# A change to a kernel

A Trainium2 kernel in Tile for eight cores. Each change is traced through the code before it is run; then its result is given, and at the end why.

## The inputs

From the reference program:

~~~python
D_MODEL = 1024
BATCH = 1
SEQ = 1024
DEPTH = 2
N_MIXERS = 2
N_SSD_LAYERS = (DEPTH + 1) // 2
N_CONV_LAYERS = DEPTH // 2
NORM_EPS = 1e-5
ADA_MODS = 6
SSD_EXPAND = 2
SSD_D_INNER = SSD_EXPAND * D_MODEL
SSD_HEAD_DIM = 64
SSD_N_HEADS = SSD_D_INNER // SSD_HEAD_DIM
SSD_N_GROUPS = 4
SSD_HEADS_PER_GROUP = SSD_N_HEADS // SSD_N_GROUPS
SSD_D_STATE = 128
SSD_CONV_K = 4
SSD_CHUNK = 128
SSD_CONV_DIM = SSD_D_INNER + 2 * SSD_N_GROUPS * SSD_D_STATE
SSD_IN_DIM = SSD_D_INNER + SSD_CONV_DIM + SSD_N_HEADS
DT_MIN = 1e-3
DT_MAX = 1e-1
SC_WIDTH = D_MODEL
SC_CONV_K = 3
D_FF = 4 * D_MODEL
kernel_name = "hybrid_ssd_shortconv_adaln_trunk"
~~~

The reference program's inputs, by name, type and shape, before any split over the cores:

~~~text
x: bfloat16 [1, 1024, 1024]
c: bfloat16 [1, 1024]
ada_w: bfloat16 [2, 1024, 6144]
ada_b: bfloat16 [2, 6144]
mix_norm_w: bfloat16 [2, 1024]
mlp_norm_w: bfloat16 [2, 1024]
mlp_up: bfloat16 [2, 1024, 4096]
mlp_down: bfloat16 [2, 4096, 1024]
ssd_in_w: bfloat16 [1, 1024, 5152]
ssd_conv_w: bfloat16 [1, 4, 3072]
ssd_conv_b: bfloat16 [1, 3072]
ssd_dt_bias: bfloat16 [1, 32]
ssd_A_log: bfloat16 [1, 32]
ssd_D: bfloat16 [1, 32]
ssd_norm_w: bfloat16 [1, 2048]
ssd_out_w: bfloat16 [1, 2048, 1024]
sc_in_w: bfloat16 [1, 1024, 3072]
sc_conv_w: bfloat16 [1, 3, 1024]
sc_out_w: bfloat16 [1, 1024, 1024]
final_norm_w: bfloat16 [1024]
~~~

## The kernel

This version passes the check below.

~~~python
import ml_dtypes
import numpy as np
import concourse.bass as bass
import concourse.tile as tile
from concourse import mybir
W8 = ("core_a", "core_b", "hbm")
BF = mybir.dt.bfloat16
F32 = mybir.dt.float32
ACT = mybir.ActivationFunctionType
OP = mybir.AluOpType
GROUPS = [list(range(8))]
NT = 256
NCH = 4
EPS = 1e-5
def input_shard_spec():
    return {
        "x": (None, None, W8),
        "mix_norm_w": (None, W8),
        "mlp_norm_w": (None, W8),
        "final_norm_w": (W8,),
        "mlp_up": (None, None, W8),
        "mlp_down": (None, W8, None),
        "ssd_norm_w": (None, W8),
        "ssd_out_w": (None, W8, None),
        "sc_conv_w": (None, None, W8),
        "sc_out_w": (None, W8, None),
    }
def kernel(tc, ins, outs):
    nc = tc.nc
    V, S, T, G = nc.vector, nc.scalar, nc.tensor, nc.gpsimd
    out = outs[0]
    eye = np.eye(128, dtype=np.float32)
    tri_np = np.triu(np.ones((128, 128), np.float32))
    consts_np = np.concatenate([eye, tri_np], axis=1).astype(ml_dtypes.bfloat16)
    sel_np = np.zeros((8, 8, 128), np.float32)
    for r in range(8):
        sel_np[r, 2 * (r // 2) : 2 * (r // 2) + 2, :] = 1.0
    sel_np = sel_np.reshape(64, 128).astype(ml_dtypes.bfloat16)
    consts_d = nc.inline_tensor(consts_np, name="consts_c")
    sel_d = nc.inline_tensor(sel_np, name="sel_c")
    pid = nc.partition_id()
    grp = pid // 2
    from contextlib import ExitStack
    with ExitStack() as st:
        pw = st.enter_context(tc.sbuf_pool(name="w", bufs=1))
        pk = st.enter_context(tc.sbuf_pool(name="wk", bufs=2))
        pp = st.enter_context(tc.psum_pool(name="ps", bufs=1))
        def mm_ps(name="mm"):
            return pp.tile([128, 512], F32, name=name, tag="mm", bufs=4)
        def st_ps(shape=(128, 512), dt=F32):
            return pp.tile(list(shape), dt, name="stp", tag="st", bufs=4)
        S.preload_act_table_set("natural_log_exp_and_others")
        consts = pw.tile([128, 256], BF, name="consts")
        ident, tri = consts[:, 0:128], consts[:, 128:256]
        prow = pw.tile([50, 128], BF, name="prow")
        xt = pw.tile([128, 8, 128], BF, name="xt")
        pb = pw.tile([128, 12], BF, name="pb")
        sel = pw.tile([8, 128], BF, name="sel")
        ada = [None] * 12
        w_in = pw.tile([128, 8, 772], BF, name="w_in")
        w_out = pw.tile([128, 2, 1024], BF, name="w_out")
        w_up = [pw.tile([128, 8, 512], BF, name=f"w_up{l}") for l in range(2)]
        w_dn = [pw.tile([128, 4, 1024], BF, name=f"w_dn{l}") for l in range(2)]
        w_sc = pw.tile([128, 8, 384], BF, name="w_sc")
        w_so = pw.tile([128, 1024], BF, name="w_so")
        def load_ada(l, m):
            ada[6 * l + m] = pw.tile([128, 8, 128], BF, name="ada", bufs=6)
            return nc.sync.dma_start(
                out=ada[6 * l + m][:],
                in_=ins["ada_w"][l, :, bass.ds(pid * 128 + 1024 * m, 128)].rearrange(
                    "(k p) f -> p k f", p=128
                ),
            )
        D = nc.scalar.dma_start
        D(out=consts[:], in_=consts_d[:, :])
        D(out=xt[:], in_=ins["x"][0].rearrange("(k p) f -> p k f", p=128))
        D(out=prow[42:50, :], in_=ins["c"][0].rearrange("(k p) -> k p", p=128))
        D(out=prow[12:14, :], in_=ins["mix_norm_w"][:, :])
        D(out=prow[14:16, :], in_=ins["mlp_norm_w"][:, :])
        D(out=prow[16:17, :], in_=ins["final_norm_w"][:].rearrange("(o f) -> o f", o=1))
        D(out=prow[17:19, :], in_=ins["ssd_norm_w"][0].rearrange("(o f) -> o f", f=128))
        D(out=prow[39:42, :], in_=ins["sc_conv_w"][0])
        DS = nc.sync.dma_start
        DS(
            out=prow[0:12, :],
            in_=ins["ada_b"].rearrange("l (m d) -> (l m) d", d=1024)[:, bass.ds(pid * 128, 128)],
        )
        load_ada(0, 1)
        load_ada(0, 0)
        cb = ins["ssd_conv_b"]
        DS(out=prow[19:21, :], in_=cb[0, bass.ds(pid * 256, 256)].rearrange("(o f) -> o f", f=128))
        cbc = cb[0, 2048:3072].rearrange("(t d) -> t d", d=512)
        DS(out=prow[21:23, :], in_=cbc[:, bass.ds(grp * 128, 128)])
        cw = ins["ssd_conv_w"][0]
        for k in range(4):
            DS(
                out=prow[23 + 2 * k : 25 + 2 * k, :],
                in_=cw[k, bass.ds(pid * 256, 256)].rearrange("(o f) -> o f", f=128),
            )
            DS(
                out=prow[31 + 2 * k : 33 + 2 * k, :],
                in_=cw[k, 2048:3072].rearrange("(t d) -> t d", d=512)[:, bass.ds(grp * 128, 128)],
            )
        for i, nm in enumerate(("ssd_dt_bias", "ssd_A_log", "ssd_D")):
            DS(
                out=pb[:, 4 * i : 4 * i + 4],
                in_=ins[nm][0, bass.ds(pid * 4, 4)].partition_broadcast(128),
            )
        DS(out=sel[:], in_=sel_d[bass.ds(pid * 8, 8), :])
        wi = ins["ssd_in_w"][0].rearrange("(k p) f -> p k f", p=128)
        DS(out=w_in[:, :, 256:512], in_=wi[:, :, bass.ds(pid * 256 + 2048, 256)])
        DS(out=w_in[:, :, 512:640], in_=wi[:, :, bass.ds(grp * 128 + 4096, 128)])
        DS(out=w_in[:, :, 640:768], in_=wi[:, :, bass.ds(grp * 128 + 4608, 128)])
        DS(out=w_in[:, :, 768:772], in_=wi[:, :, bass.ds(pid * 4 + 5120, 4)])
        DS(out=w_in[:, :, 0:256], in_=wi[:, :, bass.ds(pid * 256, 256)])
        late = []
        late.append(DS(out=w_out[:], in_=ins["ssd_out_w"][0].rearrange("(k p) f -> p k f", p=128)))
        late.append(load_ada(0, 2))
        late.append(load_ada(0, 4))
        late.append(load_ada(0, 3))
        late.append(DS(out=w_up[0][:], in_=ins["mlp_up"][0].rearrange("(k p) f -> p k f", p=128)))
        late.append(DS(out=w_dn[0][:], in_=ins["mlp_down"][0].rearrange("(k p) f -> p k f", p=128)))
        late.append(load_ada(0, 5))
        late2 = []
        late2.append(load_ada(1, 1))
        late2.append(load_ada(1, 0))
        wsc = ins["sc_in_w"][0].rearrange("(k p) f -> p k f", p=128)
        for j in range(3):
            late2.append(
                DS(out=w_sc[:, :, 128 * j : 128 * j + 128], in_=wsc[:, :, bass.ds(pid * 128 + 1024 * j, 128)])
            )
        late2.append(DS(out=w_so[:], in_=ins["sc_out_w"][0]))
        for m in (2, 4, 3):
            late2.append(load_ada(1, m))
        late2.append(DS(out=w_up[1][:], in_=ins["mlp_up"][1].rearrange("(k p) f -> p k f", p=128)))
        late2.append(DS(out=w_dn[1][:], in_=ins["mlp_down"][1].rearrange("(k p) f -> p k f", p=128)))
        late2.append(load_ada(1, 5))
        ones = pw.tile([128, 128], BF, name="ones")
        V.memset(ones[:], 1.0)
        epst = pw.tile([128, 1], F32, name="epst")
        V.memset(epst[:], EPS)
        xres = [pw.tile([128, NT], F32, name=f"xres{c}") for c in range(NCH)]
        for c in range(NCH):
            ps = st_ps((128, NT), BF)
            for t in range(2):
                T.transpose(ps[:, 128 * t : 128 * t + 128], xt[:, 2 * c + t, :], ident)
            V.tensor_copy(xres[c][:], ps[:])
        P = pw.tile([128, 50], F32, name="P")
        psp = st_ps((128, 50), BF)
        T.transpose(psp[:, 0:50], prow[0:50, :], ident[0:50, 0:50])
        V.tensor_copy(P[:], psp[:])
        csil = pw.tile([128, 8], BF, name="csil")
        ce = pw.tile([128, 8], F32, name="ce")
        S.activation(ce[:], P[:, 42:50], ACT.Exp, scale=-1.0)
        V.tensor_scalar_min(ce[:], ce[:], 1e18)
        S.activation(ce[:], ce[:], ACT.Ln, bias=1.0)
        S.activation(ce[:], ce[:], ACT.Exp, scale=-1.0)
        V.tensor_tensor(csil[:], ce[:], P[:, 42:50], OP.mult)
        mod = pw.tile([128, 12], F32, name="mod")
        aff = pw.tile([128, 4], F32, name="aff")
        def do_mod(l, m):
            i = 6 * l + m
            ps = st_ps((128, 1))
            for k in range(8):
                T.matmul(ps[:, 0:1], ada[i][:, k, :], csil[:, k : k + 1], start=k == 0, stop=k == 7)
            V.tensor_tensor(mod[:, i : i + 1], ps[:, 0:1], P[:, i : i + 1], OP.add)
            if m in (1, 4):
                j = 2 * l + (0 if m == 1 else 1)
                ncol = 12 + l if m == 1 else 14 + l
                V.scalar_tensor_tensor(
                    aff[:, j : j + 1], mod[:, i : i + 1], 1.0, P[:, ncol : ncol + 1], OP.add, OP.mult
                )
        recv = [None] * NCH
        part = [None] * NCH
        def bcast(cc, o, i, sem, **kw):
            n = cc.remote_dma_broadcast_einops(o, i, remote_sem=sem, **kw)
            cc.wait_inc(sem, n, acquire=[o])
        def reduce_residual(cc, sem, c, gcol):
            bcast(cc, recv[c][:], part[c][:], sem, rearrange="R P S F -> S P R F")
            t4 = pk.tile([128, 4, NT], BF, name="t4")
            V.tensor_tensor(t4[:], recv[c][:, 0:4, :], recv[c][:, 4:8, :], OP.add)
            t2 = pk.tile([128, 2, NT], BF, name="t2")
            V.tensor_tensor(t2[:], t4[:, 0:2, :], t4[:, 2:4, :], OP.add)
            t1 = pk.tile([128, NT], F32, name="t1")
            V.tensor_tensor(t1[:], t2[:, 0, :], t2[:, 1, :], OP.add)
            V.scalar_tensor_tensor(
                xres[c][:], t1[:], mod[:, gcol : gcol + 1], xres[c][:], OP.mult, OP.add
            )
        def row_stat(srcs, name):
            ps = st_ps((128, NT))
            for i, s in enumerate(srcs):
                T.matmul(ps[0:1, :], ones[:, 0:1], s, start=i == 0, stop=i == len(srcs) - 1)
            row = pk.tile([1, NT], BF, name="row_" + name)
            S.copy(row[:], ps[0:1, :])
            return row
        def rstd_from(stat, lhs, n):
            ps = st_ps((128, NT))
            T.matmul(ps[:], lhs, stat[:], start=True, stop=True)
            r = pk.tile([128, NT], F32, name="rstd")
            S.activation(r[:], ps[:], ACT.Ln, scale=1.0 / n, bias=epst[:])
            S.activation(r[:], r[:], ACT.Exp, scale=-0.5)
            return r
        def norm_stat(cc, sem, c, stat):
            xsq = pk.tile([128, NT], BF, name="xsq")
            S.activation(xsq[:], xres[c][:], ACT.Square)
            row = row_stat([xsq[:]], "n")
            bcast(cc, stat[:], row[:], sem, repeat="R p f -> S (R p) f")
            return rstd_from(stat, ones[0:8, :], 1024.0)
        def boundary(c, nb, gcol, j, shcol):
            stat = pk.tile([8, NT], BF, name=f"stat{c}", bufs=1)
            dst = pw.tile([128, 8, NT], BF, name="hT", tag="hT", bufs=6)
            first = gcol is None
            if not first:
                recv[c] = pw.tile([128, 8, NT], BF, name="recv", bufs=3)
            so = [stat[:], dst[:]] + ([] if first else [recv[c][:]])
            with tc.collective(
                replica_groups=GROUPS, shared_outs=so, sems=2 if first else 3, stream=c
            ) as cc:
                if not first:
                    reduce_residual(cc, cc.sems[2], c, gcol)
                r = norm_stat(cc, cc.sems[0], c, stat)
                t = pk.tile([128, NT], F32, name="ht")
                V.scalar_tensor_tensor(t[:], xres[c][:], aff[:, j : j + 1], r[:], OP.mult, OP.mult)
                hm = pk.tile([128, NT], BF, name=f"hm{c}", bufs=1)
                V.tensor_scalar_add(hm[:], t[:], mod[:, shcol : shcol + 1])
                bcast(cc, dst[:], hm[:], cc.sems[1], repeat="R P F -> S P R F")
            return dst
        def evict(i, dst, src):
            if i % 2 == 0:
                S.copy(dst, src)
            else:
                V.tensor_copy(dst, src)
        def out_proj(c, lhs, rhs, nk):
            part[c] = pw.tile([128, 8, NT], BF, name="part", bufs=3)
            for mp in range(4):
                ps = mm_ps()
                for mi in range(2):
                    m = 2 * mp + mi
                    for k in range(nk):
                        T.matmul(
                            ps[:, NT * mi : NT * mi + NT], lhs(k, m), rhs(k), start=k == 0, stop=k == nk - 1
                        )
                evict(mp, part[c][:, 2 * mp : 2 * mp + 2, :], ps[:].rearrange("p (a f) -> p a f", a=2))
        do_mod(0, 1)
        do_mod(0, 0)
        h0 = [boundary(c, 0, None, 0, 0) for c in range(NCH)]
        diag = pw.tile([128, 16, 128], BF, name="diag")
        for jt in range(4):
            for k in range(4):
                col = 23 + 2 * k + jt if jt < 2 else 31 + 2 * k + jt - 2
                V.tensor_scalar_mul(diag[:, 4 * jt + k, :], ident, P[:, col : col + 1])
        ncb = pw.tile([128, 4], F32, name="ncb")
        V.tensor_scalar_mul(ncb[:], P[:, 19:23], -1.0)
        Abc = pw.tile([128, 4], F32, name="Abc")
        S.activation(Abc[:], pb[:, 4:8], ACT.Exp)
        V.tensor_scalar_mul(Abc[:], Abc[:], -1.0)
        dtb = pw.tile([128, 4], F32, name="dtb")
        V.tensor_copy(dtb[:], pb[:, 0:4])
        dsk = pw.tile([128, 2], F32, name="dsk")
        V.tensor_copy(dsk[0:64, :], pb[0:64, 8:12].rearrange("p (t h) -> p t h", h=2)[:, :, 0])
        V.tensor_copy(dsk[64:128, :], pb[64:128, 8:12].rearrange("p (t h) -> p t h", h=2)[:, :, 1])
        for k in range(2):
            V.tensor_scalar_mul(w_out[:, k, :], w_out[:, k, :], P[:, 17 + k : 18 + k])
        xin = pw.tile([128, 4, 3 + 1024], BF, name="xin")
        V.memset(xin[:, :, 0:3], 0.0)
        Sst = pw.tile([128, 256], F32, name="Sst")
        V.memset(Sst[:], 0.0)
        Sbf = pk.tile([128, 256], BF, name="Sbf")
        V.memset(Sbf[:], 0.0)
        def silu_from_exp(e, n):
            V.tensor_scalar_min(e, e, 1e18)
            S.activation(e, e, ACT.Ln, bias=1.0)
            S.activation(e, e, ACT.Exp, scale=-1.0)
        def bc_mid(ap2, n):
            return ap2.unsqueeze(1).broadcast_to([ap2.shape[0], n, ap2.shape[1]])
        def bc_last(ap2, n):
            return ap2.unsqueeze(2).broadcast_to([ap2.shape[0], ap2.shape[1], n])
        def ssd_stage(c):
            nonlocal Sbf
            h = h0[c]
            t0 = 3 + NT * c
            for pr in range(2):
                ps = mm_ps()
                for mi in range(2):
                    jt = 2 * pr + mi
                    for k in range(8):
                        T.matmul(
                            ps[:, NT * mi : NT * mi + NT],
                            w_in[:, k, 256 + 128 * jt : 384 + 128 * jt],
                            h[:, k, :],
                            start=k == 0,
                            stop=k == 7,
                        )
                evict(pr, xin[:, 2 * pr : 2 * pr + 2, t0 : t0 + NT], ps[:].rearrange("p (a f) -> p a f", a=2))
            psd = st_ps((128, 2, 4))
            for sb in range(2):
                for k in range(8):
                    T.matmul(
                        psd[:, sb, :], h[:, k, 128 * sb : 128 * sb + 128], w_in[:, k, 768:772],
                        start=k == 0, stop=k == 7,
                    )
            dv = pk.tile([128, 2, 4], F32, name="dv")
            V.tensor_tensor(dv[:], psd[:], bc_mid(dtb[:], 2), OP.add)
            dn = pk.tile([128, 2, 4], F32, name="dn")
            V.scalar_tensor_tensor(dn[:], dv[:], -1.0, dv[:], OP.mult, OP.min)
            S.activation(dn[:], dn[:], ACT.Exp)
            S.activation(dn[:], dn[:], ACT.Ln, bias=1.0)
            dt = pk.tile([128, 2, 4], F32, name="dt")
            V.scalar_tensor_tensor(dt[:], dv[:], 0.0, dn[:], OP.max, OP.add)
            dA = pk.tile([128, 2, 4], F32, name="dA")
            V.tensor_tensor(dA[:], dt[:], bc_mid(Abc[:], 2), OP.mult)
            dAh = pk.tile([128, 2, 4], BF, name="dAh")
            V.tensor_copy(dAh[:], dA[:])
            dAl = pk.tile([128, 2, 4], BF, name="dAl")
            V.tensor_tensor(dAl[:], dA[:], dAh[:], OP.subtract)
            xc = pk.tile([128, 4, NT], BF, name="xc")
            ec = pk.tile([128, 4, NT], BF, name="ec")
            pcs = []
            for pr in range(2):
                ps = mm_ps("cv")
                for mi in range(2):
                    jt = 2 * pr + mi
                    for k in range(4):
                        T.matmul(
                            ps[:, NT * mi : NT * mi + NT],
                            diag[:, 4 * jt + k, :],
                            xin[:, jt, t0 - 3 + k : t0 - 3 + k + NT],
                            start=k == 0,
                            stop=k == 3,
                        )
                    S.activation(
                        ec[:, jt, :], ps[:, NT * mi : NT * mi + NT], ACT.Exp, scale=-1.0, bias=ncb[:, jt : jt + 1]
                    )
                e2 = ec[:, 2 * pr : 2 * pr + 2, :]
                silu_from_exp(e2, 2 * NT)
                for mi in range(2):
                    jt = 2 * pr + mi
                    V.scalar_tensor_tensor(
                        xc[:, jt, :], ps[:, NT * mi : NT * mi + NT], P[:, 19 + jt : 20 + jt], ec[:, jt, :],
                        OP.add, OP.mult,
                    )
            psz = mm_ps("z")
            for mi in range(2):
                for k in range(8):
                    T.matmul(
                        psz[:, NT * mi : NT * mi + NT], w_in[:, k, 128 * mi : 128 * mi + 128], h[:, k, :],
                        start=k == 0, stop=k == 7,
                    )
            ez = pk.tile([128, 2 * NT], BF, name="ez")
            S.activation(ez[:], psz[:], ACT.Exp, scale=-1.0)
            silu_from_exp(ez[:], 2 * NT)
            zs = pk.tile([128, 2, NT], BF, name="zs")
            V.tensor_tensor(zs[:].rearrange("p a f -> p (a f)"), psz[:], ez[:], OP.mult)
            u = pk.tile([128, 2, NT], BF, name="u")
            for sb in range(2):
                sl = slice(128 * sb, 128 * sb + 128)
                psA = st_ps((128, 4, 128))
                for hh in range(4):
                    for i, dd in enumerate((dAh, dAl)):
                        T.matmul(
                            psA[:, hh, :], dd[:, sb, hh : hh + 1].broadcast_to([128, 128]), tri,
                            start=i == 0, stop=i == 1,
                        )
                psc = st_ps((128, 512))
                for i, dd in enumerate((dAh, dAl)):
                    T.matmul(psc[:, 0:4], tri, dd[:, sb, :], start=i == 0, stop=i == 1)
                acs = pk.tile([128, 4], F32, name="acs")
                V.tensor_copy(acs[:], psc[:, 0:4])
                EA = pk.tile([128, 4, 128], BF, name="EA")
                S.activation(EA[:], psA[:], ACT.Exp)
                last = pk.tile([128, 4], F32, name="last")
                V.tensor_copy(last[:], psA[:, :, 127])
                seg = pk.tile([128, 4, 128], F32, name="seg")
                for hh in range(4):
                    V.tensor_scalar(seg[:, hh, :], psA[:, hh, :], acs[:, hh : hh + 1], 0.0, OP.subtract, OP.min)
                L = pk.tile([128, 4, 128], BF, name="L")
                S.activation(L[:], seg[:], ACT.Exp)
                dec = pk.tile([128, 4], F32, name="dec")
                S.activation(dec[:], last[:], ACT.Exp)
                ds_ = pk.tile([128, 4], F32, name="ds_")
                V.tensor_tensor(ds_[:], last[:], acs[:], OP.subtract)
                S.activation(ds_[:], ds_[:], ACT.Exp)
                pst = st_ps((128, 3, 128), BF)
                for j in range(3):
                    T.transpose(pst[:, j, :], xc[:, j, sl], ident)
                X = pk.tile([128, 4, 64], BF, name="X")
                V.tensor_tensor(
                    X[:], pst[:, 0:2, :].rearrange("p t (h q) -> p (t h) q", h=2), bc_last(dt[:, sb, :], 64), OP.mult
                )
                Bt = pk.tile([128, 128], BF, name="Bt")
                S.copy(Bt[:], pst[:, 2, :])
                Xd = pk.tile([128, 4, 64], BF, name="Xd")
                V.tensor_tensor(Xd[:], X[:], bc_last(ds_[:], 64), OP.mult)
                pss = st_ps((128, 128))
                T.matmul(pss[:], xc[:, 2, sl], xc[:, 3, sl], start=True, stop=True)
                sc = pk.tile([128, 128], BF, name="sc")
                V.tensor_tensor(sc[:], pss[:], tri, OP.mult)
                M = pk.tile([128, 4, 128], BF, name="M")
                V.tensor_tensor(M[:], L[:], bc_mid(sc[:], 4), OP.mult)
                CE = pk.tile([128, 4, 128], BF, name="CE")
                V.tensor_tensor(CE[:], EA[:], bc_mid(xc[:, 3, sl], 4), OP.mult)
                psy = st_ps((128, 2, 128))
                for hh in range(4):
                    o = psy[64 * (hh % 2) : 64 * (hh % 2) + 64, hh // 2, :]
                    T.matmul(o, X[:, hh, :], M[:, hh, :], start=True, stop=False)
                    T.matmul(o, Sbf[:, 64 * hh : 64 * hh + 64], CE[:, hh, :], start=False, stop=True)
                for t in range(2):
                    V.scalar_tensor_tensor(
                        u[:, t, sl], xc[:, t, sl], dsk[:, t : t + 1], psy[:, t, :], OP.mult, OP.add
                    )
                if not (c == NCH - 1 and sb == 1):
                    psS = st_ps((128, 256))
                    T.matmul(psS[:], Bt[:], Xd[:].rearrange("p h q -> p (h q)"), start=True, stop=True)
                    s3 = Sst[:].rearrange("p (h q) -> p h q", h=4)
                    V.tensor_tensor(s3, s3, bc_last(dec[:], 64), OP.mult)
                    V.tensor_tensor(Sst[:], Sst[:], psS[:], OP.add)
                    Sbf = pk.tile([128, 256], BF, name="Sbf")
                    V.tensor_copy(Sbf[:], Sst[:])
            yg = pk.tile([128, 2, NT], BF, name="yg", bufs=1)
            V.tensor_tensor(yg[:], u[:], zs[:], OP.mult)
            ysq = pk.tile([128, 2, NT], BF, name="ysq", bufs=1)
            S.activation(ysq[:], yg[:], ACT.Square)
            gst = pk.tile([8, NT], BF, name=f"gst{c}", bufs=1)
            with tc.collective(replica_groups=GROUPS, shared_outs=[gst[:]], sems=1, stream=c) as cc:
                row = row_stat([ysq[:, 0, :], ysq[:, 1, :]], "g")
                bcast(cc, gst[:], row[:], cc.sems[0], repeat="R p f -> S (R p) f")
            r = rstd_from(gst, sel[:], 512.0)
            ygn = pk.tile([128, 2, NT], BF, name="ygn", bufs=1)
            V.tensor_tensor(ygn[:], yg[:], bc_mid(r[:], 2), OP.mult)
            out_proj(c, lambda k, m: w_out[:, k, 128 * m : 128 * m + 128], lambda k: ygn[:, k, :], 2)
        def mlp_stage(c, h, l):
            ru = pk.tile([128, 4, NT], BF, name="ru")
            for pr in range(2):
                ps = mm_ps()
                for mi in range(2):
                    m = 2 * pr + mi
                    for k in range(8):
                        T.matmul(
                            ps[:, NT * mi : NT * mi + NT], w_up[l][:, k, 128 * m : 128 * m + 128], h[:, k, :],
                            start=k == 0, stop=k == 7,
                        )
                S.activation(
                    ru[:, 2 * pr : 2 * pr + 2, :], ps[:].rearrange("p (a f) -> p a f", a=2), ACT.Relu
                )
                V.tensor_tensor(
                    ru[:, 2 * pr : 2 * pr + 2, :], ru[:, 2 * pr : 2 * pr + 2, :], ru[:, 2 * pr : 2 * pr + 2, :], OP.mult
                )
            out_proj(c, lambda k, m: w_dn[l][:, k, 128 * m : 128 * m + 128], lambda k: ru[:, k, :], 4)
        pin = pw.tile([128, 2 + 1024], BF, name="pin")
        V.memset(pin[:, 0:2], 0.0)
        def sc_stage(c, h):
            t0 = 2 + NT * c
            ps1 = mm_ps()
            ps2 = mm_ps()
            dsts = {1: ps1[:, 0:NT], 2: ps1[:, NT : 2 * NT], 0: ps2[:, 0:NT]}
            for m in (1, 2, 0):
                for k in range(8):
                    T.matmul(
                        dsts[m], w_sc[:, k, 128 * m : 128 * m + 128], h[:, k, :], start=k == 0, stop=k == 7
                    )
            cg = pk.tile([128, NT], BF, name="cg", bufs=1)
            S.copy(cg[:], dsts[1])
            V.tensor_tensor(pin[:, t0 : t0 + NT], dsts[2], cg[:], OP.mult)
            acc = pk.tile([128, NT], F32, name="acc", bufs=1)
            V.tensor_scalar_mul(acc[:], pin[:, t0 - 2 : t0 - 2 + NT], P[:, 39:40])
            V.scalar_tensor_tensor(acc[:], pin[:, t0 - 1 : t0 - 1 + NT], P[:, 40:41], acc[:], OP.mult, OP.add)
            V.scalar_tensor_tensor(acc[:], pin[:, t0 : t0 + NT], P[:, 41:42], acc[:], OP.mult, OP.add)
            ys = pk.tile([128, NT], BF, name="ys")
            V.tensor_tensor(ys[:], dsts[0], acc[:], OP.mult)
            out_proj(c, lambda k, m: w_so[:, 128 * m : 128 * m + 128], lambda k: ys[:], 1)
        def final_stage(c):
            stat = pk.tile([8, NT], BF, name=f"stat{c}", bufs=1)
            oall = pw.tile([128, 8, NT], BF, name="oall", tag="hT", bufs=6)
            recv[c] = pw.tile([128, 8, NT], BF, name="recv", bufs=3)
            oall4 = oall[:].rearrange("p a f -> p (a f)").rearrange("p (t r f) -> p t r f", t=2, r=8)
            with tc.collective(
                replica_groups=GROUPS, shared_outs=[stat[:], oall[:], recv[c][:]], sems=3, stream=c
            ) as cc:
                reduce_residual(cc, cc.sems[2], c, 11)
                r = norm_stat(cc, cc.sems[0], c, stat)
                fo = pk.tile([128, NT], BF, name="fo")
                V.scalar_tensor_tensor(fo[:], xres[c][:], P[:, 16:17], r[:], OP.mult, OP.mult)
                pso = st_ps((128, 2, 128), BF)
                for t in range(2):
                    T.transpose(pso[:, t, :], fo[:, 128 * t : 128 * t + 128], ident)
                om = pk.tile([128, 2, 128], BF, name=f"om{c}", bufs=1)
                V.tensor_copy(om[:], pso[:])
                bcast(cc, oall4, om[:], cc.sems[1], repeat="R p t f -> S p t R f")
            nc.sync.dma_start(
                out=out[0, NT * c : NT * c + NT, :].rearrange("(t p) d -> p t d", p=128),
                in_=oall[:].rearrange("p a f -> p (a f)").rearrange("p (t d) -> p t d", t=2),
            )
        for c in range(NCH):
            ssd_stage(c)
        for m in (2, 4, 3, 5):
            do_mod(0, m)
        h1 = [boundary(c, 1, 2, 1, 3) for c in range(NCH)]
        for c in range(NCH):
            mlp_stage(c, h1[c], 0)
        for m in (1, 0, 2, 4, 3, 5):
            do_mod(1, m)
        h2 = [boundary(c, 2, 5, 2, 6) for c in range(NCH)]
        for c in range(NCH):
            sc_stage(c, h2[c])
        h3 = [boundary(c, 3, 8, 3, 9) for c in range(NCH)]
        for c in range(NCH):
            mlp_stage(c, h3[c], 1)
        for c in range(NCH):
            final_stage(c)
~~~

## The check

Each version is built for the chip and then run in the instruction-level simulator with its race detector on. The run must end, and the outputs must be finite and agree with the reference within bounds. A version can fail by a data race, a semaphore race, a deadlock, NaN or inf, wrong values, a read of memory that it has not written, or a refusal by the build. The simulator fills memory that was never written with NaN and refuses most reads of bytes that still belong to an earlier tile. Tile gives a tile its slot at its first write; tiles of one tag take their slots in the order in which the code first writes them, while other ready work may be reordered; a deadlock over slots is found when the kernel is built. The race detector takes semaphore waits and drains, with what follows from them, as order. Queue order serves between TensorE's matmuls and transposes, except in the row-tile case below; on another engine it does not order a compute instruction's write after an earlier compute instruction's read, whatever the distance. It also counts as data races, when nothing orders them, two engines on one PSUM bank and 32-partition quadrant, reads included; two matmuls from different row tiles of one tiling mode into one bank and quadrant; and two Pool instructions in which different Q7 cores both read or both write the same 16 partitions, the cores being counted from each operand's start partition. A wait on an engine's compute instruction covers its earlier compute instructions. Most reads of SBUF or PSUM bytes last written under another tensor's name are refused, padding included.

## Change 1, to the kernel above

~~~diff
--- before.py
+++ after.py
@@ -46,13 +46,16 @@
         pk = st.enter_context(tc.sbuf_pool(name="wk", bufs=2))
         pp = st.enter_context(tc.psum_pool(name="ps", bufs=1))
         def mm_ps(name="mm"):
-            return pp.tile([128, 512], F32, name=name, tag="mm", bufs=4)
+            return pp.tile([128, 512], F32, name=name, tag="mm", bufs=3)
         def st_ps(shape=(128, 512), dt=F32):
-            return pp.tile(list(shape), dt, name="stp", tag="st", bufs=4)
+            return pp.tile(list(shape), dt, name="stp", tag="st", bufs=2)
+        def ssd_ps(shape=(128, 512), dt=F32):
+            return pp.tile(list(shape), dt, name="ssp", tag="ssd", bufs=3)
         S.preload_act_table_set("natural_log_exp_and_others")
         consts = pw.tile([128, 256], BF, name="consts")
         ident, tri = consts[:, 0:128], consts[:, 128:256]
-        prow = pw.tile([50, 128], BF, name="prow")
+        prow = pw.tile([30, 128], BF, name="prow")
+        prow2 = pw.tile([20, 128], BF, name="prow2")
         xt = pw.tile([128, 8, 128], BF, name="xt")
         pb = pw.tile([128, 12], BF, name="pb")
         sel = pw.tile([8, 128], BF, name="sel")
@@ -72,69 +75,67 @@
                 ),
             )
         D = nc.scalar.dma_start
+        DS = nc.sync.dma_start
+        DG = nc.gpsimd.dma_start
         D(out=consts[:], in_=consts_d[:, :])
+        D(out=prow[22:30, :], in_=ins["c"][0].rearrange("(k p) -> k p", p=128))
         D(out=xt[:], in_=ins["x"][0].rearrange("(k p) f -> p k f", p=128))
-        D(out=prow[42:50, :], in_=ins["c"][0].rearrange("(k p) -> k p", p=128))
         D(out=prow[12:14, :], in_=ins["mix_norm_w"][:, :])
-        D(out=prow[14:16, :], in_=ins["mlp_norm_w"][:, :])
-        D(out=prow[16:17, :], in_=ins["final_norm_w"][:].rearrange("(o f) -> o f", o=1))
-        D(out=prow[17:19, :], in_=ins["ssd_norm_w"][0].rearrange("(o f) -> o f", f=128))
-        D(out=prow[39:42, :], in_=ins["sc_conv_w"][0])
-        DS = nc.sync.dma_start
-        DS(
+        load_ada(0, 1)
+        load_ada(0, 0)
+        DG(
             out=prow[0:12, :],
             in_=ins["ada_b"].rearrange("l (m d) -> (l m) d", d=1024)[:, bass.ds(pid * 128, 128)],
         )
-        load_ada(0, 1)
-        load_ada(0, 0)
-        cb = ins["ssd_conv_b"]
-        DS(out=prow[19:21, :], in_=cb[0, bass.ds(pid * 256, 256)].rearrange("(o f) -> o f", f=128))
-        cbc = cb[0, 2048:3072].rearrange("(t d) -> t d", d=512)
-        DS(out=prow[21:23, :], in_=cbc[:, bass.ds(grp * 128, 128)])
-        cw = ins["ssd_conv_w"][0]
-        for k in range(4):
-            DS(
-                out=prow[23 + 2 * k : 25 + 2 * k, :],
-                in_=cw[k, bass.ds(pid * 256, 256)].rearrange("(o f) -> o f", f=128),
-            )
-            DS(
-                out=prow[31 + 2 * k : 33 + 2 * k, :],
-                in_=cw[k, 2048:3072].rearrange("(t d) -> t d", d=512)[:, bass.ds(grp * 128, 128)],
-            )
-        for i, nm in enumerate(("ssd_dt_bias", "ssd_A_log", "ssd_D")):
-            DS(
-                out=pb[:, 4 * i : 4 * i + 4],
-                in_=ins[nm][0, bass.ds(pid * 4, 4)].partition_broadcast(128),
-            )
-        DS(out=sel[:], in_=sel_d[bass.ds(pid * 8, 8), :])
+        DG(out=prow[14:16, :], in_=ins["mlp_norm_w"][:, :])
+        DG(out=prow[16:17, :], in_=ins["final_norm_w"][:].rearrange("(o f) -> o f", o=1))
+        DG(out=prow[17:19, :], in_=ins["ssd_norm_w"][0].rearrange("(o f) -> o f", f=128))
+        DG(out=prow[19:22, :], in_=ins["sc_conv_w"][0])
         wi = ins["ssd_in_w"][0].rearrange("(k p) f -> p k f", p=128)
         DS(out=w_in[:, :, 256:512], in_=wi[:, :, bass.ds(pid * 256 + 2048, 256)])
         DS(out=w_in[:, :, 512:640], in_=wi[:, :, bass.ds(grp * 128 + 4096, 128)])
         DS(out=w_in[:, :, 640:768], in_=wi[:, :, bass.ds(grp * 128 + 4608, 128)])
         DS(out=w_in[:, :, 768:772], in_=wi[:, :, bass.ds(pid * 4 + 5120, 4)])
         DS(out=w_in[:, :, 0:256], in_=wi[:, :, bass.ds(pid * 256, 256)])
-        late = []
-        late.append(DS(out=w_out[:], in_=ins["ssd_out_w"][0].rearrange("(k p) f -> p k f", p=128)))
-        late.append(load_ada(0, 2))
-        late.append(load_ada(0, 4))
-        late.append(load_ada(0, 3))
-        late.append(DS(out=w_up[0][:], in_=ins["mlp_up"][0].rearrange("(k p) f -> p k f", p=128)))
-        late.append(DS(out=w_dn[0][:], in_=ins["mlp_down"][0].rearrange("(k p) f -> p k f", p=128)))
-        late.append(load_ada(0, 5))
-        late2 = []
-        late2.append(load_ada(1, 1))
-        late2.append(load_ada(1, 0))
+        cb = ins["ssd_conv_b"]
+        D(out=prow2[0:2, :], in_=cb[0, bass.ds(pid * 256, 256)].rearrange("(o f) -> o f", f=128))
+        cbc = cb[0, 2048:3072].rearrange("(t d) -> t d", d=512)
+        D(out=prow2[2:4, :], in_=cbc[:, bass.ds(grp * 128, 128)])
+        cw = ins["ssd_conv_w"][0]
+        for k in range(4):
+            D(
+                out=prow2[4 + 2 * k : 6 + 2 * k, :],
+                in_=cw[k, bass.ds(pid * 256, 256)].rearrange("(o f) -> o f", f=128),
+            )
+            D(
+                out=prow2[12 + 2 * k : 14 + 2 * k, :],
+                in_=cw[k, 2048:3072].rearrange("(t d) -> t d", d=512)[:, bass.ds(grp * 128, 128)],
+            )
+        for i, nm in enumerate(("ssd_dt_bias", "ssd_A_log", "ssd_D")):
+            D(
+                out=pb[:, 4 * i : 4 * i + 4],
+                in_=ins[nm][0, bass.ds(pid * 4, 4)].partition_broadcast(128),
+            )
+        D(out=sel[:], in_=sel_d[bass.ds(pid * 8, 8), :])
         wsc = ins["sc_in_w"][0].rearrange("(k p) f -> p k f", p=128)
-        for j in range(3):
-            late2.append(
+        def load_sc():
+            return [
                 DS(out=w_sc[:, :, 128 * j : 128 * j + 128], in_=wsc[:, :, bass.ds(pid * 128 + 1024 * j, 128)])
-            )
-        late2.append(DS(out=w_so[:], in_=ins["sc_out_w"][0]))
-        for m in (2, 4, 3):
-            late2.append(load_ada(1, m))
-        late2.append(DS(out=w_up[1][:], in_=ins["mlp_up"][1].rearrange("(k p) f -> p k f", p=128)))
-        late2.append(DS(out=w_dn[1][:], in_=ins["mlp_down"][1].rearrange("(k p) f -> p k f", p=128)))
-        late2.append(load_ada(1, 5))
+                for j in range(3)
+            ] + [DS(out=w_so[:], in_=ins["sc_out_w"][0])]
+        def load_out():
+            return [DS(out=w_out[:], in_=ins["ssd_out_w"][0].rearrange("(k p) f -> p k f", p=128))]
+        def load_up(l):
+            return [DS(out=w_up[l][:], in_=ins["mlp_up"][l].rearrange("(k p) f -> p k f", p=128))]
+        def load_dn(l):
+            return [DS(out=w_dn[l][:], in_=ins["mlp_down"][l].rearrange("(k p) f -> p k f", p=128))]
+        def gate(loads, ins_):
+            for ld in loads:
+                tc.add_manual_dep(
+                    ld.ins, ins_.ins.name,
+                    mybir.DependencyInfo(mybir.DependencyClass.Sync, mybir.DependencyReason.DATA),
+                    reason="load order",
+                )
         ones = pw.tile([128, 128], BF, name="ones")
         V.memset(ones[:], 1.0)
         epst = pw.tile([128, 1], F32, name="epst")
@@ -145,17 +146,17 @@
             for t in range(2):
                 T.transpose(ps[:, 128 * t : 128 * t + 128], xt[:, 2 * c + t, :], ident)
             V.tensor_copy(xres[c][:], ps[:])
-        P = pw.tile([128, 50], F32, name="P")
-        psp = st_ps((128, 50), BF)
-        T.transpose(psp[:, 0:50], prow[0:50, :], ident[0:50, 0:50])
+        P = pw.tile([128, 30], F32, name="P")
+        psp = st_ps((128, 30), BF)
+        T.transpose(psp[:, 0:30], prow[0:30, :], ident[0:30, 0:30])
         V.tensor_copy(P[:], psp[:])
         csil = pw.tile([128, 8], BF, name="csil")
         ce = pw.tile([128, 8], F32, name="ce")
-        S.activation(ce[:], P[:, 42:50], ACT.Exp, scale=-1.0)
+        S.activation(ce[:], P[:, 22:30], ACT.Exp, scale=-1.0)
         V.tensor_scalar_min(ce[:], ce[:], 1e18)
         S.activation(ce[:], ce[:], ACT.Ln, bias=1.0)
         S.activation(ce[:], ce[:], ACT.Exp, scale=-1.0)
-        V.tensor_tensor(csil[:], ce[:], P[:, 42:50], OP.mult)
+        V.tensor_tensor(csil[:], ce[:], P[:, 22:30], OP.mult)
         mod = pw.tile([128, 12], F32, name="mod")
         aff = pw.tile([128, 4], F32, name="aff")
         def do_mod(l, m):
@@ -244,13 +245,17 @@
         do_mod(0, 1)
         do_mod(0, 0)
         h0 = [boundary(c, 0, None, 0, 0) for c in range(NCH)]
+        P2 = pw.tile([128, 20], F32, name="P2")
+        psp2 = st_ps((128, 20), BF)
+        T.transpose(psp2[:, 0:20], prow2[0:20, :], ident[0:20, 0:20])
+        V.tensor_copy(P2[:], psp2[:])
         diag = pw.tile([128, 16, 128], BF, name="diag")
         for jt in range(4):
             for k in range(4):
-                col = 23 + 2 * k + jt if jt < 2 else 31 + 2 * k + jt - 2
-                V.tensor_scalar_mul(diag[:, 4 * jt + k, :], ident, P[:, col : col + 1])
+                col = 4 + 2 * k + jt if jt < 2 else 12 + 2 * k + jt - 2
+                V.tensor_scalar_mul(diag[:, 4 * jt + k, :], ident, P2[:, col : col + 1])
         ncb = pw.tile([128, 4], F32, name="ncb")
-        V.tensor_scalar_mul(ncb[:], P[:, 19:23], -1.0)
+        V.tensor_scalar_mul(ncb[:], P2[:, 0:4], -1.0)
         Abc = pw.tile([128, 4], F32, name="Abc")
         S.activation(Abc[:], pb[:, 4:8], ACT.Exp)
         V.tensor_scalar_mul(Abc[:], Abc[:], -1.0)
@@ -259,8 +264,9 @@
         dsk = pw.tile([128, 2], F32, name="dsk")
         V.tensor_copy(dsk[0:64, :], pb[0:64, 8:12].rearrange("p (t h) -> p t h", h=2)[:, :, 0])
         V.tensor_copy(dsk[64:128, :], pb[64:128, 8:12].rearrange("p (t h) -> p t h", h=2)[:, :, 1])
-        for k in range(2):
-            V.tensor_scalar_mul(w_out[:, k, :], w_out[:, k, :], P[:, 17 + k : 18 + k])
+        ddiag = pw.tile([128, 2, 128], BF, name="ddiag")
+        for t in range(2):
+            V.tensor_scalar_mul(ddiag[:, t, :], ident, dsk[:, t : t + 1])
         xin = pw.tile([128, 4, 3 + 1024], BF, name="xin")
         V.memset(xin[:, :, 0:3], 0.0)
         Sst = pw.tile([128, 256], F32, name="Sst")
@@ -275,23 +281,26 @@
             return ap2.unsqueeze(1).broadcast_to([ap2.shape[0], n, ap2.shape[1]])
         def bc_last(ap2, n):
             return ap2.unsqueeze(2).broadcast_to([ap2.shape[0], ap2.shape[1], n])
-        def ssd_stage(c):
-            nonlocal Sbf
+        xins = pw.tile([128, 2, 1024], BF, name="zbuf")
+        def proj_stage(c):
             h = h0[c]
             t0 = 3 + NT * c
-            for pr in range(2):
+            first = None
+            for pr in range(3):
                 ps = mm_ps()
                 for mi in range(2):
-                    jt = 2 * pr + mi
+                    col = 256 * ((pr + 1) % 3) + 128 * mi
                     for k in range(8):
-                        T.matmul(
-                            ps[:, NT * mi : NT * mi + NT],
-                            w_in[:, k, 256 + 128 * jt : 384 + 128 * jt],
-                            h[:, k, :],
-                            start=k == 0,
-                            stop=k == 7,
+                        m_ = T.matmul(
+                            ps[:, NT * mi : NT * mi + NT], w_in[:, k, col : col + 128], h[:, k, :],
+                            start=k == 0, stop=k == 7,
                         )
-                evict(pr, xin[:, 2 * pr : 2 * pr + 2, t0 : t0 + NT], ps[:].rearrange("p (a f) -> p a f", a=2))
+                        first = first or m_
+                src = ps[:].rearrange("p (a f) -> p a f", a=2)
+                if pr < 2:
+                    evict(pr, xin[:, 2 * pr : 2 * pr + 2, t0 : t0 + NT], src)
+                else:
+                    evict(c, xins[:, :, NT * c : NT * c + NT], src)
             psd = st_ps((128, 2, 4))
             for sb in range(2):
                 for k in range(8):
@@ -301,6 +310,10 @@
                     )
             dv = pk.tile([128, 2, 4], F32, name="dv")
             V.tensor_tensor(dv[:], psd[:], bc_mid(dtb[:], 2), OP.add)
+            return dv, first
+        def ssd_stage(c, dv):
+            nonlocal Sbf
+            t0 = 3 + NT * c
             dn = pk.tile([128, 2, 4], F32, name="dn")
             V.scalar_tensor_tensor(dn[:], dv[:], -1.0, dv[:], OP.mult, OP.min)
             S.activation(dn[:], dn[:], ACT.Exp)
@@ -336,32 +349,25 @@
                 for mi in range(2):
                     jt = 2 * pr + mi
                     V.scalar_tensor_tensor(
-                        xc[:, jt, :], ps[:, NT * mi : NT * mi + NT], P[:, 19 + jt : 20 + jt], ec[:, jt, :],
+                        xc[:, jt, :], ps[:, NT * mi : NT * mi + NT], P2[:, jt : jt + 1], ec[:, jt, :],
                         OP.add, OP.mult,
                     )
-            psz = mm_ps("z")
-            for mi in range(2):
-                for k in range(8):
-                    T.matmul(
-                        psz[:, NT * mi : NT * mi + NT], w_in[:, k, 128 * mi : 128 * mi + 128], h[:, k, :],
-                        start=k == 0, stop=k == 7,
-                    )
-            ez = pk.tile([128, 2 * NT], BF, name="ez")
-            S.activation(ez[:], psz[:], ACT.Exp, scale=-1.0)
-            silu_from_exp(ez[:], 2 * NT)
+            zin = xins[:, :, NT * c : NT * c + NT]
             zs = pk.tile([128, 2, NT], BF, name="zs")
-            V.tensor_tensor(zs[:].rearrange("p a f -> p (a f)"), psz[:], ez[:], OP.mult)
-            u = pk.tile([128, 2, NT], BF, name="u")
+            S.activation(zs[:], zin, ACT.Exp, scale=-1.0)
+            silu_from_exp(zs[:], 2 * NT)
+            V.tensor_tensor(zs[:], zin, zs[:], OP.mult)
+            yg = pk.tile([128, 2, NT], BF, name="yg")
             for sb in range(2):
                 sl = slice(128 * sb, 128 * sb + 128)
-                psA = st_ps((128, 4, 128))
+                psA = ssd_ps((128, 4, 128))
                 for hh in range(4):
                     for i, dd in enumerate((dAh, dAl)):
                         T.matmul(
                             psA[:, hh, :], dd[:, sb, hh : hh + 1].broadcast_to([128, 128]), tri,
                             start=i == 0, stop=i == 1,
                         )
-                psc = st_ps((128, 512))
+                psc = ssd_ps((128, 512))
                 for i, dd in enumerate((dAh, dAl)):
                     T.matmul(psc[:, 0:4], tri, dd[:, sb, :], start=i == 0, stop=i == 1)
                 acs = pk.tile([128, 4], F32, name="acs")
@@ -380,7 +386,7 @@
                 ds_ = pk.tile([128, 4], F32, name="ds_")
                 V.tensor_tensor(ds_[:], last[:], acs[:], OP.subtract)
                 S.activation(ds_[:], ds_[:], ACT.Exp)
-                pst = st_ps((128, 3, 128), BF)
+                pst = ssd_ps((128, 3, 128), BF)
                 for j in range(3):
                     T.transpose(pst[:, j, :], xc[:, j, sl], ident)
                 X = pk.tile([128, 4, 64], BF, name="X")
@@ -391,7 +397,7 @@
                 S.copy(Bt[:], pst[:, 2, :])
                 Xd = pk.tile([128, 4, 64], BF, name="Xd")
                 V.tensor_tensor(Xd[:], X[:], bc_last(ds_[:], 64), OP.mult)
-                pss = st_ps((128, 128))
+                pss = ssd_ps((128, 128))
                 T.matmul(pss[:], xc[:, 2, sl], xc[:, 3, sl], start=True, stop=True)
                 sc = pk.tile([128, 128], BF, name="sc")
                 V.tensor_tensor(sc[:], pss[:], tri, OP.mult)
@@ -399,25 +405,23 @@
                 V.tensor_tensor(M[:], L[:], bc_mid(sc[:], 4), OP.mult)
                 CE = pk.tile([128, 4, 128], BF, name="CE")
                 V.tensor_tensor(CE[:], EA[:], bc_mid(xc[:, 3, sl], 4), OP.mult)
-                psy = st_ps((128, 2, 128))
-                for hh in range(4):
-                    o = psy[64 * (hh % 2) : 64 * (hh % 2) + 64, hh // 2, :]
-                    T.matmul(o, X[:, hh, :], M[:, hh, :], start=True, stop=False)
-                    T.matmul(o, Sbf[:, 64 * hh : 64 * hh + 64], CE[:, hh, :], start=False, stop=True)
+                psy = ssd_ps((128, 2, 128))
                 for t in range(2):
-                    V.scalar_tensor_tensor(
-                        u[:, t, sl], xc[:, t, sl], dsk[:, t : t + 1], psy[:, t, :], OP.mult, OP.add
-                    )
+                    T.matmul(psy[:, t, :], ddiag[:, t, :], xc[:, t, sl], start=True, stop=False)
+                    for hp in range(2):
+                        hh = 2 * t + hp
+                        o = psy[64 * hp : 64 * hp + 64, t, :]
+                        T.matmul(o, X[:, hh, :], M[:, hh, :], start=False, stop=False)
+                        T.matmul(o, Sbf[:, 64 * hh : 64 * hh + 64], CE[:, hh, :], start=False, stop=True)
+                V.tensor_tensor(yg[:, :, sl], psy[:], zs[:, :, sl], OP.mult)
                 if not (c == NCH - 1 and sb == 1):
-                    psS = st_ps((128, 256))
+                    psS = ssd_ps((128, 256))
                     T.matmul(psS[:], Bt[:], Xd[:].rearrange("p h q -> p (h q)"), start=True, stop=True)
                     s3 = Sst[:].rearrange("p (h q) -> p h q", h=4)
                     V.tensor_tensor(s3, s3, bc_last(dec[:], 64), OP.mult)
                     V.tensor_tensor(Sst[:], Sst[:], psS[:], OP.add)
                     Sbf = pk.tile([128, 256], BF, name="Sbf")
                     V.tensor_copy(Sbf[:], Sst[:])
-            yg = pk.tile([128, 2, NT], BF, name="yg", bufs=1)
-            V.tensor_tensor(yg[:], u[:], zs[:], OP.mult)
             ysq = pk.tile([128, 2, NT], BF, name="ysq", bufs=1)
             S.activation(ysq[:], yg[:], ACT.Square)
             gst = pk.tile([8, NT], BF, name=f"gst{c}", bufs=1)
@@ -435,7 +439,7 @@
                 for mi in range(2):
                     m = 2 * pr + mi
                     for k in range(8):
-                        T.matmul(
+                        m_ = T.matmul(
                             ps[:, NT * mi : NT * mi + NT], w_up[l][:, k, 128 * m : 128 * m + 128], h[:, k, :],
                             start=k == 0, stop=k == 7,
                         )
@@ -446,6 +450,7 @@
                     ru[:, 2 * pr : 2 * pr + 2, :], ru[:, 2 * pr : 2 * pr + 2, :], ru[:, 2 * pr : 2 * pr + 2, :], OP.mult
                 )
             out_proj(c, lambda k, m: w_dn[l][:, k, 128 * m : 128 * m + 128], lambda k: ru[:, k, :], 4)
+            return m_
         pin = pw.tile([128, 2 + 1024], BF, name="pin")
         V.memset(pin[:, 0:2], 0.0)
         def sc_stage(c, h):
@@ -462,9 +467,9 @@
             S.copy(cg[:], dsts[1])
             V.tensor_tensor(pin[:, t0 : t0 + NT], dsts[2], cg[:], OP.mult)
             acc = pk.tile([128, NT], F32, name="acc", bufs=1)
-            V.tensor_scalar_mul(acc[:], pin[:, t0 - 2 : t0 - 2 + NT], P[:, 39:40])
-            V.scalar_tensor_tensor(acc[:], pin[:, t0 - 1 : t0 - 1 + NT], P[:, 40:41], acc[:], OP.mult, OP.add)
-            V.scalar_tensor_tensor(acc[:], pin[:, t0 : t0 + NT], P[:, 41:42], acc[:], OP.mult, OP.add)
+            V.tensor_scalar_mul(acc[:], pin[:, t0 - 2 : t0 - 2 + NT], P[:, 19:20])
+            V.scalar_tensor_tensor(acc[:], pin[:, t0 - 1 : t0 - 1 + NT], P[:, 20:21], acc[:], OP.mult, OP.add)
+            V.scalar_tensor_tensor(acc[:], pin[:, t0 : t0 + NT], P[:, 21:22], acc[:], OP.mult, OP.add)
             ys = pk.tile([128, NT], BF, name="ys")
             V.tensor_tensor(ys[:], dsts[0], acc[:], OP.mult)
             out_proj(c, lambda k, m: w_so[:, 128 * m : 128 * m + 128], lambda k: ys[:], 1)
@@ -490,20 +495,56 @@
                 out=out[0, NT * c : NT * c + NT, :].rearrange("(t p) d -> p t d", p=128),
                 in_=oall[:].rearrange("p a f -> p (a f)").rearrange("p (t d) -> p t d", t=2),
             )
-        for c in range(NCH):
-            ssd_stage(c)
+        dvs, first = [None] * NCH, [None] * NCH
+        h1, h2, h3 = [None] * NCH, [None] * NCH, [None] * NCH
+        def proj(c):
+            dvs[c], first[c] = proj_stage(c)
+        proj(0)
+        gate(load_out(), first[0])
+        for k in range(2):
+            V.tensor_scalar_mul(w_out[:, k, :], w_out[:, k, :], P[:, 17 + k : 18 + k])
+        proj(1)
+        ssd_stage(0, dvs[0])
+        gate([load_ada(0, 2), load_ada(0, 4), load_ada(0, 3)], first[1])
+        for m in (2, 4, 3):
+            do_mod(0, m)
+        h1[0] = boundary(0, 1, 2, 1, 3)
+        proj(2)
+        gate(load_up(0) + load_dn(0), first[2])
+        ssd_stage(1, dvs[1])
+        h1[1] = boundary(1, 1, 2, 1, 3)
+        proj(3)
+        mlp_stage(0, h1[0], 0)
+        gate([load_ada(0, 5), load_ada(1, 1), load_ada(1, 0)] + load_sc(), first[3])
+        for m in (5, 7, 6):
+            do_mod(m // 6, m % 6)
+        ssd_stage(2, dvs[2])
+        h1[2] = boundary(2, 1, 2, 1, 3)
+        mlp_stage(1, h1[1], 0)
+        h2[0] = boundary(0, 2, 5, 2, 6)
+        ssd_stage(3, dvs[3])
+        h1[3] = boundary(3, 1, 2, 1, 3)
+        h2[1] = boundary(1, 2, 5, 2, 6)
+        m2 = mlp_stage(2, h1[2], 0)
+        gate([load_ada(1, m) for m in (2, 4, 3)] + load_up(1) + load_dn(1) + [load_ada(1, 5)], m2)
         for m in (2, 4, 3, 5):
-            do_mod(0, m)
-        h1 = [boundary(c, 1, 2, 1, 3) for c in range(NCH)]
-        for c in range(NCH):
-            mlp_stage(c, h1[c], 0)
-        for m in (1, 0, 2, 4, 3, 5):
             do_mod(1, m)
-        h2 = [boundary(c, 2, 5, 2, 6) for c in range(NCH)]
-        for c in range(NCH):
-            sc_stage(c, h2[c])
-        h3 = [boundary(c, 3, 8, 3, 9) for c in range(NCH)]
-        for c in range(NCH):
-            mlp_stage(c, h3[c], 1)
-        for c in range(NCH):
-            final_stage(c)
+        h2[2] = boundary(2, 2, 5, 2, 6)
+        sc_stage(0, h2[0])
+        mlp_stage(3, h1[3], 0)
+        h3[0] = boundary(0, 3, 8, 3, 9)
+        h2[3] = boundary(3, 2, 5, 2, 6)
+        sc_stage(1, h2[1])
+        h3[1] = boundary(1, 3, 8, 3, 9)
+        sc_stage(2, h2[2])
+        h3[2] = boundary(2, 3, 8, 3, 9)
+        mlp_stage(0, h3[0], 1)
+        sc_stage(3, h2[3])
+        h3[3] = boundary(3, 3, 8, 3, 9)
+        final_stage(0)
+        mlp_stage(1, h3[1], 1)
+        final_stage(1)
+        mlp_stage(2, h3[2], 1)
+        final_stage(2)
+        mlp_stage(3, h3[3], 1)
+        final_stage(3)
~~~

### Trace

1. Hunks in order.
 a. PSUM tags: `mm` 4→3, `st` 4→2, new `ssd` with 3.
 b. `prow` 50→30 rows, new `prow2` of 20 rows; small loads move to the scalar and gpsimd queues; weight loads become functions; `gate` adds manual dependencies.
 c. `P` is 30 columns; `csil` reads columns 22:30.
 d. New `P2`, `ddiag`; `diag` and `ncb` read `P2`; the `w_out` scaling moves.
 e. `proj_stage` split out, z kept in `xins`; `dv` is handed to `ssd_stage`.
 f. `zs` from `xins`; `u` and `ez` gone; `yg` at two buffers.
 g. Six `ssd_ps` tiles; D term added by matmul in `psy`.
 h. `mlp_stage` returns `m_`; short-conv columns 19:22.
 i. The stages are interleaved by hand.

2. PSUM count: 3 + 2 + 3 = 8 banks, each tile padded to one. The largest tiles, [128,512] fp32 and (128,4,128) fp32, are 2048 B, one bank. Exactly full.

3. Are all rows of `prow` and `prow2` written before their transposes? `prow`: 0:12 ada_b, 12:14 mix, 14:16 mlp, 16:17 final, 17:19 ssd_norm, 19:22 sc_conv, 22:30 c: 30 rows, no hole. `prow2`: 0:2 and 2:4 bias; k=0 writes 4:6 and 12:14, k=1 6:8 and 14:16, k=3 10:12 and 18:20. No hole. Readers: jt=0,k=0 column 4; jt=1,k=3 column 11; jt=2,k=0 column 12; jt=3,k=3 column 19. `ncb` and the conv bias use 0:4. sc taps use 19, 20, 21; `w_out` uses 17, 18; final uses 16. Every index matches its row.

4. Are the transposes legal? `psp` writes 30 bf16 columns and `psp2` 20; both counts are even, so the Trainium skill's pairing rule for 2-byte transposes leaves each element at its own address. Both contract from partition 0, as does the K=8 `ones[0:8, :]` matmul, so no second row tile appears.

5. Moved DMAs. Three scalar loads formerly on sync, and `ada_b` on gpsimd, use `bass.ds(pid * ...)`. Where `nc.partition_id()` puts its register is not printed. The language lowers expressions per engine, so no fault is shown. The tensors carry the dtypes that HWDGE copied before without a cast, and gpsimd may do plain loads.

6. `gate(loads, ins_)` ties each load to a matmul already emitted. Can it close a cycle? `load_out` is tied to `first[0]`, which needs only `h0[0]` and `w_in`. (0,2),(0,4),(0,3) are tied to `first[1]`; up/dn(0) to `first[2]`; (0,5),(1,1),(1,0) and sc to `first[3]`; the last group to `m2`. None of those matmuls needs a load of its own group: `m2` multiplies `w_up[0]` by `h1[2]`. Even with the edge read the other way, a load would need only slots released by earlier `do_mod` calls. No cycle.

7. `ada` has 6 slots; order of writes: (0,1),(0,0),(0,2),(0,4),(0,3),(0,5),(1,1),(1,0),(1,2),(1,4),(1,3),(1,5). The seventh needs (0,1) read: done before `h0`. The ninth needs (0,2), read by `do_mod(0, 2)` after `ssd_stage(0)`; the twelfth needs (0,5), read in the loop `for m in (5, 7, 6)`. That loop gives (0,5),(1,1),(1,0). Each reader precedes the write that reuses its slot.

8. Are `mod` and `aff` ready? `h1[0]` reads mod 2, aff 1, mod 3: made by `do_mod` 2, 4, 3 just above. `h2[0]` reads mod 5, aff 2, mod 6: made in the loop above. `h3[0]` reads 8, aff 3, 9 after the l=1 loop; final reads 11. All earlier in code.

9. `hT`, 6 slots: h0[0..3], h1[0], h1[1], h1[2], h2[0], h1[3], h2[1], h2[2], h3[0], h2[3], h3[1], h3[2], h3[3], then four `oall`. Seventh h1[2] needs h0[0]: read in `proj(0)`. Ninth h1[3] needs h0[2]: `proj(2)`. Thirteenth h2[3] needs h1[2]: `mlp_stage(2)`. Fourteenth h3[1] needs h2[0]: `sc_stage(0)`. Fifteenth needs h1[3]: `mlp_stage(3)`. Sixteenth needs h2[1]: `sc_stage(1)`. `oall` 0..3 need h2[2], h3[0], h2[3], h3[1], all read by then. No slot waits on later code.

10. `part`, 3 slots: ssd0, ssd1, mlp0, ssd2, mlp1, ssd3, mlp2, sc0, mlp3, sc1, sc2, mlp0', sc3, mlp1', mlp2', mlp3'. Before ssd3, ssd2's part is sent in `h1[2]` and mlp0's in `h2[0]`. Before sc0, mlp1's is sent in `h2[1]`. Before mlp2', mlp0''s is sent in `final_stage(0)`. `recv` is consumed within its own collective. Each `part[c]` is sent before the next `out_proj` of the same c overwrites the name.

11. `dv` has two buffers but crosses stages. dv0, dv1, then ssd0 reads dv0, then dv2; ssd1 reads dv1 before `proj(3)` writes dv3. Never three alive.

12. PSUM slots. `ssd`: psA, psc, pst, then pss needs one of them read; psA is read by EA, last and seg, where seg needs only acs from psc. psy and psS need a free slot too; the readers of psA, psc and pst stand before. `sc_stage` holds two `mm` tiles and both are read before `out_proj`. `st` tiles are each evacuated before two more are needed.

13. The accumulation in `psy`, the hardest spot. For t=0 `ddiag` writes 128 partitions, columns 0:128, `start=True`; bits are cleared over the bank, then set there. X and Sbf matmuls with `start=False` add on partitions 0:64, then 64:128. For t=1 `start=True` clears the whole bank's bits, but the t=0 columns have received their last addition and keep their data. By the Trainium skill's page on PSUM only bits are cleared. All contractions span 128 rows, so one row tile, in order. The sum dsk·xc + XM + S·CE is the old `u`; D from bf16 `pb` stays exact in `ddiag`.

14. z path: pr=0 column 256, pr=1 column 512, pr=2 column 0, so x, B/C, z land as `w_in` holds them. `zs` = z·sigmoid(z) in place. `yg[:, :, sl]` takes one PSUM and one SBUF input; both halves are written before `ysq`. z is rounded to bf16 earlier, a small change.

15. `xin`: `ssd_stage(1)` reads from column 256, written by `proj(0)`. `w_out` is scaled before its first reader, after `load_out`.

16. SBUF, padded to 32 B: pool w 147136, wk 62592, together 209728, of about 208 KiB. About 3100 B remain. Growth came from `zbuf` 4096, `ddiag` 512, `yg` 1024, `prow2` 256, `P2` 96, against 4096 dropped with `u` and `ez`.

17. Weighing: no fault found. The riskiest new access is the `start=False` addition onto the `ddiag` product, closed by its `start=True` over all 128 partitions of the same columns. Remaining doubts are unseen builder behaviour: `pid` on other queues, the `Sync` manual edge, interleaved collective streams, and the narrow space margin. The forecast is a pass.

Verdict before the run: it passes the check (chance of passing: 77 in 100).

### Result

The version passed the check.

## Why change 1 passed

A near version produced NaN or inf:

~~~text
concourse.bass_interp.WorkerFailure: Worker process crashed during simulation: 1 (exit code 1), 2 (exit code 1), 3 (exit code 1), 4 (exit code 1), 5 (exit code 1), 6 (exit code 1), 7 (exit code 1), 8 (exit code 1)
Worker 1 raised bass_rust.NonfiniteError: stp_182 has 2560 nan elements, 40%
(The other workers' errors are in this exception's `raised`, and on stderr.)
~~~

From that version to this one (the hunks that bear on the fault; one other is left out):

~~~diff
--- before.py
+++ after.py
@@ -55,5 +55,5 @@
         consts = pw.tile([128, 256], BF, name="consts")
         ident, tri = consts[:, 0:128], consts[:, 128:256]
-        prow = pw.tile([50, 128], BF, name="prow")
+        prow = pw.tile([30, 128], BF, name="prow")
         prow2 = pw.tile([20, 128], BF, name="prow2")
         xt = pw.tile([128, 8, 128], BF, name="xt")
@@ -79,5 +79,5 @@
         DG = nc.gpsimd.dma_start
         D(out=consts[:], in_=consts_d[:, :])
-        D(out=prow[42:50, :], in_=ins["c"][0].rearrange("(k p) -> k p", p=128))
+        D(out=prow[22:30, :], in_=ins["c"][0].rearrange("(k p) -> k p", p=128))
         D(out=xt[:], in_=ins["x"][0].rearrange("(k p) f -> p k f", p=128))
         D(out=prow[12:14, :], in_=ins["mix_norm_w"][:, :])
@@ -91,5 +91,5 @@
         DG(out=prow[16:17, :], in_=ins["final_norm_w"][:].rearrange("(o f) -> o f", o=1))
         DG(out=prow[17:19, :], in_=ins["ssd_norm_w"][0].rearrange("(o f) -> o f", f=128))
-        DG(out=prow[39:42, :], in_=ins["sc_conv_w"][0])
+        DG(out=prow[19:22, :], in_=ins["sc_conv_w"][0])
         wi = ins["ssd_in_w"][0].rearrange("(k p) f -> p k f", p=128)
         DS(out=w_in[:, :, 256:512], in_=wi[:, :, bass.ds(pid * 256 + 2048, 256)])
@@ -147,15 +147,15 @@
                 T.transpose(ps[:, 128 * t : 128 * t + 128], xt[:, 2 * c + t, :], ident)
             V.tensor_copy(xres[c][:], ps[:])
-        P = pw.tile([128, 50], F32, name="P")
-        psp = st_ps((128, 50), BF)
-        T.transpose(psp[:, 0:50], prow[0:50, :], ident[0:50, 0:50])
+        P = pw.tile([128, 30], F32, name="P")
+        psp = st_ps((128, 30), BF)
+        T.transpose(psp[:, 0:30], prow[0:30, :], ident[0:30, 0:30])
         V.tensor_copy(P[:], psp[:])
         csil = pw.tile([128, 8], BF, name="csil")
         ce = pw.tile([128, 8], F32, name="ce")
-        S.activation(ce[:], P[:, 42:50], ACT.Exp, scale=-1.0)
+        S.activation(ce[:], P[:, 22:30], ACT.Exp, scale=-1.0)
         V.tensor_scalar_min(ce[:], ce[:], 1e18)
         S.activation(ce[:], ce[:], ACT.Ln, bias=1.0)
         S.activation(ce[:], ce[:], ACT.Exp, scale=-1.0)
-        V.tensor_tensor(csil[:], ce[:], P[:, 42:50], OP.mult)
+        V.tensor_tensor(csil[:], ce[:], P[:, 22:30], OP.mult)
         mod = pw.tile([128, 12], F32, name="mod")
         aff = pw.tile([128, 4], F32, name="aff")
@@ -407,10 +407,11 @@
                 V.tensor_tensor(CE[:], EA[:], bc_mid(xc[:, 3, sl], 4), OP.mult)
                 psy = ssd_ps((128, 2, 128))
-                for hh in range(4):
-                    o = psy[64 * (hh % 2) : 64 * (hh % 2) + 64, hh // 2, :]
-                    T.matmul(o, X[:, hh, :], M[:, hh, :], start=True, stop=False)
-                    T.matmul(o, Sbf[:, 64 * hh : 64 * hh + 64], CE[:, hh, :], start=False, stop=False)
                 for t in range(2):
-                    T.matmul(psy[:, t, :], ddiag[:, t, :], xc[:, t, sl], start=False, stop=True)
+                    T.matmul(psy[:, t, :], ddiag[:, t, :], xc[:, t, sl], start=True, stop=False)
+                    for hp in range(2):
+                        hh = 2 * t + hp
+                        o = psy[64 * hp : 64 * hp + 64, t, :]
+                        T.matmul(o, X[:, hh, :], M[:, hh, :], start=False, stop=False)
+                        T.matmul(o, Sbf[:, 64 * hh : 64 * hh + 64], CE[:, hh, :], start=False, stop=True)
                 V.tensor_tensor(yg[:, :, sl], psy[:], zs[:, :, sl], OP.mult)
                 if not (c == NCH - 1 and sb == 1):
~~~

The place most likely to break is the split of `prow`. The passing version writes every row the transpose reads: `prow[0:12]`, `[12:14]`, `[14:16]`, `[16:17]`, `[17:19]`, `[19:22]` and `[22:30]`, 30 rows in all, before `prow[0:30, :]` is transposed.

The near version kept `[50, 128]` and loaded `c` at 42:50 and `sc_conv_w` at 39:42, while the convolution rows had moved to `prow2`. Rows 19 to 38 had no writer, yet `prow[0:50, :]` was read. That is 20 × 128 = 2560 elements of 6400, 40%, exactly what the message reports for `stp_182`, so it is the `psp` transpose output. The rule is the check's: unwritten memory holds NaN.

A second fault in the near version was never reached (not run). There the `start=True` of `hh` = 2 and 3 cleared the bank's bits, so the later `ddiag` matmul for t=0, with `start=False`, would overwrite the sum, by the skill page on PSUM. The passing version issues `ddiag` first, with `start=True` over all 128 partitions, and finishes t=0 before t=1's `start=True`. Clearing bits leaves t=0's finished data intact.

On a chip. No chip run of this version is shown, and a pass in the simulator leaves that open.

The trace in hindsight. The forecast was right. Step 3 decided it, counting 30 rows "no hole"; step 13 closes the accumulation order. Step 5 is false: "Three scalar loads formerly on sync". There are 14: two for the bias, eight for the convolution weights, three into `pb`, one into `sel`, some indexed by `grp`. The conclusion stands. Step 16 recounts correctly: 147136 + 62592 = 209728, leaving about 3100. The pass settles, in the simulator, the doubts of step 17: `pid` on other queues, the `Sync` edge, interleaved streams and the space margin. Step 5 rested on unprinted builder behaviour (the `pid` register); step 6 did not know the edge's direction, which is not printed either, but argued both.

To carry over. When a packed parameter tile is split in two, list every row range written and compare it with the range the transpose reads. When a term is added to a PSUM sum, check that no later `start=True` in that bank and quadrant precedes its addition.
